# A change to a kernel

A Trainium2 kernel in raw Bass. Each change is traced through the code before it is run; then its result is given, and at the end why.

## The inputs

From the reference program:

~~~python
D_MODEL = 2048
BATCH = 1
SEQ = 256
DEPTH = 1
N_HEADS = 16
QK_NOPE_DIM = 128
QK_ROPE_DIM = 64
V_HEAD_DIM = 128
Q_LORA_RANK = 768
KV_LORA_RANK = 512
CONV_CHANNELS = D_MODEL
CONV_WIDTH = 31
CONV_PAD = CONV_WIDTH // 2
D_FF = 5632
ROPE_THETA = 10000.0
NORM_EPS = 1e-6
Q_BLOCK = 128
POS_OFFSET_MAX = 1024
COLS_CONV = 2 * CONV_CHANNELS
COLS_QDOWN = Q_LORA_RANK
COLS_KVDOWN = KV_LORA_RANK
COLS_KROPE = QK_ROPE_DIM
COLS_GATE_CONV = D_MODEL
COLS_GATE_MLA = D_MODEL
IN_COLS = COLS_CONV + COLS_QDOWN + COLS_KVDOWN + COLS_KROPE + COLS_GATE_CONV + COLS_GATE_MLA
IN_SPLITS = list(np.cumsum([COLS_CONV, COLS_QDOWN, COLS_KVDOWN, COLS_KROPE, COLS_GATE_CONV]).tolist())
kernel_name = "hybrid_conformer_mla_gated_encoder"
~~~

The reference program's inputs, by name, type and shape:

~~~text
x: float32 [1, 256, 2048]
positions: int32 [1, 256]
ffn1_norm_g: float32 [1, 2048]
ffn1_w_gate: float32 [1, 2048, 5632]
ffn1_w_up: float32 [1, 2048, 5632]
ffn1_w_down: float32 [1, 5632, 2048]
mix_norm_g: float32 [1, 2048]
w_in: float32 [1, 2048, 9536]
conv_w_dw: float32 [1, 31, 2048]
conv_b_dw: float32 [1, 2048]
conv_ln_g: float32 [1, 2048]
conv_ln_b: float32 [1, 2048]
conv_w_pw_out: float32 [1, 2048, 2048]
mla_q_norm_g: float32 [1, 768]
mla_w_uq: float32 [1, 768, 3072]
mla_kv_norm_g: float32 [1, 512]
mla_w_ukv: float32 [1, 512, 4096]
mla_w_o: float32 [1, 2048, 2048]
w_out: float32 [1, 2048, 2048]
ffn2_norm_g: float32 [1, 2048]
ffn2_w_gate: float32 [1, 2048, 5632]
ffn2_w_up: float32 [1, 2048, 5632]
ffn2_w_down: float32 [1, 5632, 2048]
final_norm_g: float32 [2048]
~~~

## The kernel

This version passes the check below. Parts that the changes do not touch are left out, as marked.

~~~python
from contextlib import ExitStack
import numpy as np
import concourse.bass as bass
from concourse import mybir
F32 = mybir.dt.float32
F32R = mybir.dt.float32r
I32 = mybir.dt.int32
ALU = mybir.AluOpType
ACT = mybir.ActivationFunctionType
AX = mybir.AxisListType
P = 128
T = 256
D = 2048
KT = D // P
D_FF = 5632
FT = D_FF // P
N_HEADS = 16
PAIRS = N_HEADS // 2
ROPE = 64
KV_RANK = 512
Q_RANK = 768
KVT = KV_RANK // P
QT = Q_RANK // P
TAPS = 31
# ... lines 25 to 28 left out
WIDE = 512
# ... lines 30 to 36 left out
class Group:
    def __init__(self, kind, stage, i, width, deep, u0):
        self.kind, self.stage, self.i, self.width, self.deep, self.u0 = kind, stage, i, width, deep, u0
        self.n = deep // DEEP
        self.last = u0 + self.n - 1
        self.pair = 0
        self.act_before = 0
        self.dve_before = 0
        self.turn = 0
        self.turns = 0
class Turn:
    def __init__(self, hi_before, lo_before, hi, lo):
# ... lines 49 to 55 stand in the diff
    def __init__(self):
        self.groups, self.turns, self.units = [], [], []
        self.u = self.acts = self.dves = self.his = self.los = 0
        for i in range(11):
            self.add("gate", "ffn1_up", i, WIDE, KT)
            self.add("up", "ffn1_up", i, WIDE, KT)
        for i in range(4):
            self.add("resid" , "ffn1_down", i, WIDE, FT)
        for i in range(4):
            self.add("glu_gate", "conv_in", i, WIDE, KT)
            self.add("glu", "conv_in", i, WIDE, KT)
        self.add("kv", "latents", 0, WIDE, KT)
# ... lines 68 to 74 stand in the diff
            self.add("sig_mla", "mla_gate", i, WIDE, KT)
        for i in range(2):
            self.add("qrope", "q_rope", i, WIDE, QT)
        self.heads = self.u
        for g in range(PAIRS):
# ... lines 80 to 86 stand in the diff
            self.add("mla", "mla_out", i, WIDE, KT)
        self.fore_turn = self.more_turns(8, 1, 0)
        self.back_turn = self.more_turns(8, 2, 0)
        for i in range(4):
            self.add("merge", "conv_out", i, WIDE, KT)
        for i in range(4):
            self.add("resid", "w_out", i, WIDE, KT)
        for i in range(11):
            self.add("gate", "ffn2_up", i, WIDE, KT)
            self.add("up", "ffn2_up", i, WIDE, KT)
        for i in range(4):
            self.add("final", "ffn2_down", i, WIDE, FT)
        self.ends = {g.last: n for n, g in enumerate(self.groups)}
        self.starts = {g.u0: n for n, g in enumerate(self.groups)}
        self.turn_at = {g.last + TURN_AFTER.get(g.kind, 2): n for n, g in enumerate(self.groups) if g.turns}
        pair = 0
        for n, g in enumerate(self.groups):
            if n == self.first_mla:
                pair = 0
            g.pair = pair
            pair = (pair + 1) % 3
    def add(self, kind, stage, i, width, deep):
        g = Group(kind, stage, i, width, deep, self.u)
        g.act_before, g.dve_before = self.acts, self.dves
        if kind in ON_ACT:
# ... lines 112 to 114 left out
        if kind in TURNS:
            n, hi, lo = TURNS[kind]
# ... lines 117 to 122 left out
    def more_turns(self, n, hi, lo):
        first = len(self.turns)
        for _ in range(n):
            self.turns.append(Turn(self.his, self.los, hi, lo))
            self.his += hi
            self.los += lo
        return first
# ... lines 130 to 133 left out
def encoder(nc, streams, xt_in, x_in, pos_in, gains_in, final_in, taps_in, const_in, freq_in, out):
    plan = Plan()
    groups, turns, units = plan.groups, plan.turns, plan.units
    n_units = len(units)
    H0 = plan.heads
    M0 = plan.at("mla_out")
    with ExitStack() as ctx:
        def sb(name, shape, dt=F32, stack=ctx):
            return stack.enter_context(nc.sbuf_tensor(name, shape, dt))
        def sem(name):
            return ctx.enter_context(nc.semaphore(name))
        raw = sb("raw", [P, SLOTS, UNIT])
        w_hi = sb("w_hi", [P, SLOTS, UNIT], F32R)
        w_lo = sb("w_lo", [P, SLOTS, UNIT], F32R)
        x = sb("x", [P, 2, D])
        h = sb("h", [P, KT, 2, T], F32R)
        identity = sb("identity", [P, P])
        gains = sb("gains", [P, 5 * KT + QT + KVT, 1])
        taps = sb("taps", [P, KT, TAPS + 1])
        pos_i = sb("pos_i", [P, 2], I32)
        pos_f = sb("pos_f", [P, 2])
        freq = sb("freq", [P, 2, ROPE])
        trig = sb("trig", [P, 2, 2, ROPE])
        sums = sb("sums", [P, 8, 2, 4])
# ... lines 158 to 163 left out
        rstd_q = sb("rstd_q", [P, 2])
        rstd_ln = sb("rstd_ln", [P, 2])
        neg_mean = sb("neg_mean", [P, 2])
        row_max = sb("row_max", [P, 2, 2])
        row_sum = sb("row_sum", [P, 2, 2])
# ... lines 169 to 175 stand in the diff
        laps = sb("laps", [P, 2, 2, ROPE], F32, outs)
        outs.close()
        prod = sb("prod", [P, 2, WIDE])
        opened = sb("opened", [P, 2, WIDE])
        conv_squares = opened[:, :, :].rearrange("p a b -> p (a b)")
        active = prod[:, :, :].rearrange("p a (b t) -> p (a b) t", b=2)
        sb("before_hidden", [P, 240])
        outs = ExitStack()
        hidden = sb("hidden", [P, FT, 2, T], F32R, outs)
        final_gain = sb("final_gain", [P, D], F32, outs)
        outs.close()
        outs = ExitStack()
        x0_squares = sb("x0_squares", [P, 2, D], F32, outs)
        sb("before_xt", [P, FT * 2 * T - KT * T - 2 * D], F32, outs)
        xt = sb("xt", [P, KT, T], F32, outs)
        outs.close()
        padded = sb("padded", [P, KT, T + 2 * PAD])
        conv = padded[:, :, PAD:PAD + T]
        sb("before_attn", [P, 32])
        outs = ExitStack()
# ... lines 196 to 205 stand in the diff
        cq_raw = sb("cq_raw", [P, 2, Q_RANK], F32, outs)
        kr = sb("kr", [P, 2, ROPE], F32, outs)
        kr_cos = sb("kr_cos", [P, 2, ROPE], F32, outs)
        kr_sin = sb("kr_sin", [P, 2, ROPE], F32, outs)
        k_rot = sb("k_rot", [P, 2, 2, ROPE], F32, outs)
        outs.close()
        sig_mla = sb("sig_mla", [P, 2, D])
        outs = ExitStack()
        conv_tok = sb("conv_tok", [P, 2, D], F32, outs)
# ... lines 215 to 224 stand in the diff
            gain[name] = gains[:, at:at + n, :]
            at += n
        bank = [ctx.enter_context(nc.psum_tensor(f"bank{n}", [P, WIDE], F32)) for n in range(6)]
        turned_bank = [ctx.enter_context(nc.psum_tensor(f"turned{n}", [P, WIDE], F32)) for n in range(2)]
        q_bank, k_bank, v_bank, out_bank = bank[0], bank[1], bank[2], bank[3]
# ... lines 230 to 234 left out
        xt_loaded = [sem(f"xt_loaded{j}") for j in range(KT // DEEP)]
# ... lines 236 to 241 left out
        unit_used = sem("unit_used")
# ... lines 243 to 245 left out
        turn_hi = sem("turn_hi")
        turn_lo = sem("turn_lo")
# ... lines 248 to 259 left out
        angle_step = sem("angle_step")
        angle_ready = sem("angle_ready")
        trig_ready = sem("trig_ready")
        cleared = sem("cleared")
        tap_made = sem("tap_made")
# ... lines 265 to 270 stand in the diff
        scores_ready = sem("scores_ready")
        max_step = sem("max_step")
        max_ready = sem("max_ready")
        exp_ready = sem("exp_ready")
        inv_ready = sem("inv_ready")
# ... lines 276 to 296 left out
        def turn_freed(n):
            t = turns[n]
            return (turn_lo, t.lo_before + t.lo) if t.lo else (turn_hi, t.hi_before + t.hi)
# ... lines 300 to 303 left out
        NEXT_GAIN = {"ffn1_down": "mix", "w_out": "ffn2"}
        FACTOR = {"ffn1_down": 0.5, "w_out": 1.0, "ffn2_down": 0.5}
        KV_END, Q_END = plan.stage("latents")[0].last, plan.stage("latents")[2].last
        MIX_END = plan.stage("ffn1_down")[-1].last
        FFN2_END = plan.stage("w_out")[-1].last
        D1 = plan.at("ffn1_down")
        TAIL = n_units - SLOTS
        HALF = D // 2
        BY_DVE = 1216
        X0_AT, OPEN_AT = 12, 16
        FORE, BACK = M0 + 6, M0 + 21
# ... lines 315 to 321 stand in the diff
            return t % 3 != 1
        def taps_made(n):
            return 4 * sum(by_scalar(m % TAPS) for m in range(n + 1))
        def taps_done(n):
# ... lines 326 to 329 left out
        def _(sp):
# ... lines 331 to 335 left out
            def load_xt(u):
                k = slice(DEEP * u, DEEP * (u + 1))
# ... lines 338 to 350 left out
            for u in range(KT // DEEP, n_units):
                if u == plan.at("ffn2_up") + 8:
                    sp.wait_ge(unit_used, plan.at("ffn2_up"))
                    sp.dma_start(final_gain[:, :], final_in).then_inc(final_loaded, 16)
                load(u)
                if X0_AT - 4 <= u < X0_AT:
                    cols = slice(WIDE * (u - X0_AT + 4), WIDE * (u - X0_AT + 5))
                    sp.dma_start(x[:, :, cols], x_in[:, :, cols]).then_inc(x_loaded, 16)
# ... lines 359 to 362 left out
            for n in range(2):
                cols = slice(BY_DVE // 2 * n, BY_DVE // 2 * (n + 1))
                sp.wait_ge(out_by_dve, n + 2)
                sp.dma_start(out[:, 1, cols], x[:, 1, cols]).then_inc(stored, 16)
            sp.wait_ge(stored, 80)
        @block.scalar
        def _(act):
            def round_unit(u):
# ... lines 371 to 373 left out
                if u >= SLOTS:
                    act.wait_ge(unit_used, u + 1 - SLOTS)
                act.activation(w_hi[:, j, 0:n], raw[:, j, 0:n], ACT.Copy).then_inc(hi_ready, 1)
# ... lines 377 to 380 left out
            def square(src, dst, acc, kept=1):
# ... lines 382 to 384 left out
                act.activation(dst, src, ACT.Square, accum_out=acc).then_inc(squared, 1)
            def finish(n):
                g = groups[n]
                cols = columns_of(g)
                if g.kind in ("gate", "glu_gate"):
                    func = ACT.Silu if g.kind == "gate" else ACT.Sigmoid
                    act.wait_ge(unit_used, g.last + 1)
# ... lines 392 to 398 left out
                elif g.kind in ("sig_conv", "sig_mla"):
                    dst = sig_conv if g.kind == "sig_conv" else sig_mla
                    act.wait_ge(unit_used, g.last + 1)
                    act.wait_ge(factor_ready, STAT["mix"])
                    if g.kind == "sig_mla":
                        act.wait_ge(turned, plan.k_turn + 1)
# ... lines 405 to 407 left out
                elif g.kind in ("resid", "final"):
                    stat = STAT[NEXT_STAT[g.stage]]
                    for tt in range(2):
                        act.wait_ge(by_dve, g.dve_before + tt + 1)
                        square(x[:, tt, cols], opened[:, tt, :], sums[:, stat, tt, g.i:g.i + 1])
                elif g.kind == "kv":
# ... lines 414 to 416 left out
                elif g.kind == "q1":
# ... lines 418 to 420 left out
            def take_turns(n):
                g = groups[n]
                for b in range(g.turns):
                    t = turned_bank[(g.turn + b) % 2]
# ... lines 425 to 432 stand in the diff
                        for r in range(2):
                            act.activation(dst[:, k + r, 0, :], pair[:, r, :], ACT.Copy,
# ... lines 435 to 442 stand in the diff
                    act.activation(c_q[:, 4 + r, 0, :], turned_bank[plan.q_turn % 2][:, r * T:(r + 1) * T], ACT.Copy,
                                   scale=gain["q"][:, 4 + r, :]).then_inc(turn_hi, 1)
                t = turned_bank[plan.k_turn % 2]
                act.wait_ge(turned, plan.k_turn + 1)
# ... lines 447 to 453 stand in the diff
                    return
                if t == 0:
                    g = plan.stage("conv_in")[2 * i + 1]
                    act.wait_ge(turn_hi, turns[g.turn + 1].hi_before + 1)
                    act.wait_ge(cleared, 4)
                    if n:
                        act.wait_ge(tap_done, taps_done(n - 1))
                    for r in range(4):
                        m = 4 * i + r
                        act.activation(conv_acc[:, r, :], padded[:, m, 0:T], ACT.Identity, scale=taps[:, m, 0:1],
# ... lines 464 to 480 left out
            def attend_scale(p):
                for j in range(2):
                    act.wait_ge(inv_ready, 2 * p + j + 1)
                    for q in range(2):
                        cols = slice(q * T, (q + 1) * T)
                        act.activation(probs[:, j, cols], probs[:, j, cols], ACT.Copy,
                                       scale=row_inv[:, j, q:q + 1]).then_inc(probs_ready, 1)
            def attend_turn(p):
                for j in range(2):
                    n = plan.probs_turn + 2 * p + j
                    act.wait_ge(turned, n + 1)
                    act.activation(probs_t[:, j, :], turned_bank[n % 2][:, :], ACT.Copy).then_inc(turn_hi, 1)
            def attend_out(p):
                act.wait_ge(value_summed, p + 1)
                if p == 4:
# ... lines 496 to 512 stand in the diff
                act.wait_ge(turned, t + 1)
                act.activation(conv_tok[:, tt, WIDE * i:WIDE * (i + 1)], turned_bank[t % 2][:, :], ACT.Copy,
                               accum_out=sums[:, 0, tt, i:i + 1]).then_inc(turn_hi, 1)
            def deviate(i):
# ... lines 517 to 522 left out
            def back(n):
# ... lines 524 to 527 left out
                for r in range(2):
                    k = 2 * n + r
                    act.activation(active[:, k % 4, :], turned_bank[t % 2][:, r * T:(r + 1) * T], ACT.Silu,
                                   scale=gain["ln_g"][:, k, :], bias=gain["ln_b"][:, k, :]).then_inc(turn_hi, 1)
            act.wait_ge(table_input, 1)
            act.activation(table[:, :], total[:, :], ACT.Copy).then_inc(table_loaded, 1)
            for u in range(n_units):
                s, part = (u - H0) // 4 - 1, (u - H0) % 4
                if part == 0 and 1 <= s <= PAIRS:
                    attend_exp(s - 1)
                if u == 0:
                    act.wait_ge(first_loaded, 16)
                    act.activation(w_hi[:, 0, 0:WIDE], raw[:, 0, 0:WIDE], ACT.Copy).then_inc(first_hi, 1)
                    act.wait_ge(gains_loaded, 16)
                if u < KT // DEEP:
                    act.wait_ge(xt_loaded[u], 16)
                    for k in range(DEEP * u, DEEP * (u + 1)):
                        act.activation(h[:, k, 0, :], xt[:, k, :], ACT.Copy, scale=gain["ffn1"][:, k, :]).then_inc(xt_hi, 1)
                if u == 0:
                    act.wait_ge(raw_loaded[0], 16)
                    act.activation(w_hi[:, 0, WIDE:UNIT], raw[:, 0, WIDE:UNIT], ACT.Copy).then_inc(hi_ready, 1)
# ... lines 549 to 570 left out
                    act.activation(trig[:, :, :, :].rearrange("p a b c -> p (a b c)"),
                                   trig[:, :, :, :].rearrange("p a b c -> p (a b c)"), ACT.Sin).then_inc(trig_ready, 1)
                for n in range(taps_due(u), taps_due(u + 1)):
                    make_tap(n)
                if part == 0 and 1 <= s <= PAIRS:
# ... lines 576 to 581 stand in the diff
                    keep_values(s)
                if part == 3 and 1 <= s <= PAIRS:
                    attend_turn(s - 1)
                if FORE <= u - AHEAD < FORE + 8:
                    fore(u - AHEAD - FORE)
# ... lines 587 to 602 left out
            for tt in range(2):
# ... lines 604 to 609 left out
                cols = slice((HALF, BY_DVE)[tt], D)
                act.activation(x[:, tt, cols], x[:, tt, cols], ACT.Copy, scale=rstd[:, tt:tt + 1]).then_inc(out_by_act, 1)
# ... lines 612 to 614 left out
        def _(pe):
            def multiply(dst, fixed, moving, first, last):
                fixed_hi, fixed_lo = fixed
                moving_hi, moving_lo = moving
                pe.matmul(dst, fixed_hi, moving_hi, start=first, stop=False)
                pe.matmul(dst, fixed_hi, moving_lo, start=False, stop=False)
                return pe.matmul(dst, fixed_lo, moving_hi, start=False, stop=last)
            def turn(n, src, first_column):
                if n > 1:
                    pe.wait_ge(*turn_freed(n - 2))
                for r in range(2):
                    for tt in range(2):
                        c = first_column + r * P
                        last = pe.transpose(turned_bank[n % 2][:, r * T + tt * P:r * T + (tt + 1) * P],
                                            src[:, tt, c:c + P], identity[:, :])
                last.then_inc(turned, 1)
# ... lines 631 to 648 left out
            def late_turns():
# ... lines 650 to 654 left out
                for tt in range(2):
                    last = pe.transpose(turned_bank[n % 2][:, tt * P:(tt + 1) * P],
# ... lines 657 to 678 left out
            def wait_stationary(g, k):
                if g.stage == "ffn1_up":
                    pe.wait_ge(xt_lo, k + 2)
                elif g.stage in ("ffn1_down", "ffn2_down"):
                    pe.wait_ge(turn_lo, low_turned(g.stage[:4] + "_up", ("up",), k))
                elif g.stage == "conv_in":
                    pe.wait_ge(turn_lo, low_turned("ffn1_down", ("resid",), k))
                elif g.stage == "q_rope":
                    t = turns[plan.q_turn]
                    pe.wait_ge(turn_lo, t.lo_before + t.lo)
# ... lines 689 to 692 left out
                elif g.stage == "w_out":
                    pe.wait_ge(turn_lo, low_turned("conv_out", ("merge",), k))
                elif g.stage == "ffn2_up":
                    pe.wait_ge(turn_lo, low_turned("w_out", ("resid",), k))
            def wide_unit(u, g):
# ... lines 698 to 703 left out
                for r in range(DEEP):
# ... lines 705 to 709 left out
                    for tt in range(2):
                        tokens = slice(tt * P, (tt + 1) * P)
                        last = multiply(banks(g)[tt][:, 0:w], (fixed[:, k, 0, tokens], fixed[:, k, 1, tokens]), moving,
                                        k == 0, k == g.deep - 1)
                last.then_inc(unit_used, 1)
            def last_units():
                g = groups[-1]
                for tt in range(2):
                    tokens = slice(tt * P, (tt + 1) * P)
                    for u in range(TAIL, n_units):
                        if tt == 0:
                            pe.wait_ge(lo_ready, u + 1)
                        for r in range(DEEP):
                            k = DEEP * (u - g.u0) + r
                            cols = slice(r * WIDE, (r + 1) * WIDE)
                            last = multiply(banks(g)[tt][:, :], (hidden[:, k, 0, tokens], hidden[:, k, 1, tokens]),
                                            (w_hi[:, u % SLOTS, cols], w_lo[:, u % SLOTS, cols]), False, k == g.deep - 1)
                        if tt == 1:
                            last.then_inc(unit_used, 1)
                    if tt == 0:
                        last.then_inc(first_tile_done, 1)
            def attend_scores(p):
# ... lines 732 to 738 stand in the diff
                    pe.wait_ge(*freed(groups[plan.first_mla - 3]))
                for j in range(2):
# ... lines 741 to 748 stand in the diff
                    n = plan.probs_turn + 2 * p + j
                    pe.wait_ge(*turn_freed(n - 2))
                    pe.wait_ge(probs_ready, 4 * p + 2 * j + 2)
                    for q in range(2):
                        for k in range(2):
                            last = pe.transpose(turned_bank[n % 2][:, k * T + q * P:k * T + (q + 1) * P],
                                                probs[:, j, q * T + k * P:q * T + (k + 1) * P], identity[:, :])
                    last.then_inc(turned, 1)
            def attend_values(p):
                pe.wait_ge(v_copied, p + 1)
                if p:
                    pe.wait_ge(head_hi, 2 * p)
                    pe.wait_ge(head_lo, 2 * p)
# ... lines 762 to 772 stand in the diff
                return w_hi[:, u % SLOTS, cols], w_lo[:, u % SLOTS, cols]
            def head_pair(s):
                u = H0 + 4 * s
                if s:
                    attend_scores(s - 1)
                pe.wait_ge(q_copied, s) if s else pe.wait_ge(*freed(groups[plan.first_mla - 2]))
                for j in range(2):
                    pe.wait_ge(lo_ready, u + j + 1)
                    for k in range(QT):
                        last = multiply(q_bank[:, j * T:(j + 1) * T], block_of(u + j, k),
                                        (c_q[:, k, 0, :], c_q[:, k, 1, :]), k == 0, k == QT - 1)
                    last.then_inc(unit_used, 1)
# ... lines 785 to 789 left out
                pe.wait_ge(k_copied, s) if s else pe.wait_ge(*freed(groups[plan.first_mla - 2]))
                for j in range(2):
                    for k in range(KVT):
                        last = multiply(k_bank[:, j * T:(j + 1) * T], block_of(u + 2, KVT * j + k),
                                        (c_kv[:, k, 0, :], c_kv[:, k, 1, :]), k == 0, k == KVT - 1)
                last.then_inc(unit_used, 1)
                pe.wait_ge(lo_ready, u + 4)
                pe.wait_ge(v_copied, s) if s else pe.wait_ge(*freed(groups[plan.first_mla - 1]))
                slot = (u + 3) % SLOTS
                for tt in range(2):
                    tokens = slice(tt * P, (tt + 1) * P)
                    for k in range(KVT):
                        cols = slice(2 * P * k, 2 * P * (k + 1))
                        last = multiply(v_bank[:, tt * T:(tt + 1) * T], (c_kv[:, k, 0, tokens], c_kv[:, k, 1, tokens]),
                                        (w_hi[:, slot, cols], w_lo[:, slot, cols]), k == 0, k == KVT - 1)
                last.then_inc(unit_used, 1)
# ... lines 806 to 810 left out
            def fore(n):
# ... lines 812 to 815 left out
                for r in range(4):
                    last = pe.transpose(turned_bank[t % 2][:, r * P:(r + 1) * P],
                                        conv[:, 4 * i + r, tt * P:(tt + 1) * P], identity[:, :])
                last.then_inc(turned, 1)
# ... lines 820 to 850 left out
        def _(dve):
# ... lines 852 to 888 left out
            def finish(n):
# ... lines 890 to 892 left out
                b, cols = banks(g), columns_of(g)
# ... lines 894 to 911 left out
                elif g.kind == "q0":
                    for tt in range(2):
                        dve.tensor_scalar(cq_raw[:, tt, 0:WIDE], b[tt][:, :], rstd[:, tt:tt + 1], None,
                                          ALU.mult).then_inc(by_dve, 1)
                elif g.kind == "q1":
                    n = Q_RANK - WIDE
                    for tt in range(2):
                        dve.tensor_scalar(kr[:, tt, :], b[tt][:, n:n + ROPE], rstd[:, tt:tt + 1], None,
                                          ALU.mult).then_inc(key_step, 1)
                        dve.tensor_scalar(cq_raw[:, tt, WIDE:Q_RANK], b[tt][:, 0:n], rstd[:, tt:tt + 1], None,
                                          ALU.mult).then_inc(by_dve, 1)
                elif g.kind == "qrope":
                    rotate_queries(g, b)
                elif g.kind == "mla":
                    for tt in range(2):
                        dve.tensor_tensor(sig_mla[:, tt, cols], b[tt][:, :], sig_mla[:, tt, cols],
                                          ALU.mult).then_inc(by_dve, 1)
                elif g.kind == "merge":
                    for tt in range(2):
                        dve.tensor_tensor(sig_conv[:, tt, cols], b[tt][:, :], sig_conv[:, tt, cols],
                                          ALU.mult).then_inc(by_dve, 1)
# ... lines 933 to 936 left out
            def rotate_queries(g, b):
# ... lines 938 to 941 left out
                for tt in range(2):
                    src, cosines, sines = heads_of(b[tt][:, :]), heads_of(prod[:, tt, :]), heads_of(opened[:, tt, :])
                    sin, cos = trig[:, tt, 0, :], trig[:, tt, 1, :]
                    dve.tensor_tensor(cosines, src, cos[:, None, :].to_broadcast((P, 8, ROPE)),
                                      ALU.mult).then_inc(query_step, 1)
                    dve.tensor_tensor(sines[:, :, 0:half], src[:, :, half:ROPE],
                                      sin[:, None, 0:half].to_broadcast((P, 8, half)), ALU.mult).then_inc(query_step, 1)
                    dve.tensor_tensor(sines[:, :, half:ROPE], src[:, :, 0:half],
                                      sin[:, None, half:ROPE].to_broadcast((P, 8, half)), ALU.mult).then_inc(by_dve, 1)
# ... lines 951 to 954 left out
            def rotate_keys():
                half = ROPE // 2
                dve.wait_ge(trig_ready, 1)
                dve.wait_ge(key_step, 2)
                dve.tensor_tensor(kr_cos[:, :, :], kr[:, :, :], trig[:, :, 1, :], ALU.mult).then_inc(key_step, 1)
                dve.tensor_tensor(kr_sin[:, :, 0:half], kr[:, :, half:ROPE], trig[:, :, 0, 0:half],
                                  ALU.mult).then_inc(key_step, 1)
                dve.tensor_tensor(kr_sin[:, :, half:ROPE], kr[:, :, 0:half], trig[:, :, 0, half:ROPE],
                                  ALU.mult).then_inc(key_step, 1)
# ... lines 964 to 966 left out
            def take_turns(n):
                g = groups[n]
                for b in range(g.turns):
                    t = turns[g.turn + b]
                    if not t.lo:
# ... lines 972 to 979 stand in the diff
                    else:
                        dst, col = {"kv": (c_kv, "kv"), "q1": (c_q, "q"), "resid": (h, NEXT_GAIN.get(g.stage))}[g.kind]
                        dve.wait_ge(turn_hi, t.hi_before + t.hi)
                        for r in range(2):
                            dve.scalar_tensor_tensor(out=dst[:, k + r, 1, :], in0=pair[:, r, :], scalar=gain[col][:, k + r, :],
                                                     in1=dst[:, k + r, 0, :], op0=ALU.mult,
                                                     op1=ALU.subtract).then_inc(turn_lo, 1)
            def take_late_turns():
                dve.wait_ge(turn_hi, turns[plan.q_turn].hi_before + 2)
                for r in range(2):
# ... lines 990 to 1000 stand in the diff
                dve.tensor_copy(pos_f[:, :], pos_i[:, :]).then_inc(pos_float, 1)
                dve.wait_ge(pos_float, 1)
                for tt in range(2):
                    dve.tensor_scalar(angle[:, tt, :, :], freq[:, :, :], pos_f[:, tt:tt + 1], None,
                                      ALU.mult).then_inc(angle_step, 1)
                dve.wait_ge(angle_step, 2)
                for n, shift in enumerate((0.0, 0.25)):
                    dve.tensor_scalar(laps[:, :, n, :], angle[:, :, n, :], 1.0 / (2.0 * np.pi), shift,
                                      ALU.mult, ALU.add).then_inc(angle_step, 1)
                dve.wait_ge(angle_step, 4)
                linked(dve.tensor_scalar(laps[:, :, :, :], laps[:, :, :, :], ROUNDER, ROUNDER, ALU.add, ALU.subtract))
            def reduced_angles():
                src = angle
                for c in TWO_PI_PARTS:
                    linked(dve.scalar_tensor_tensor(out=trig[:, :, :, :], in0=laps[:, :, :, :], scalar=-c,
                                                    in1=src[:, :, :, :], op0=ALU.mult, op1=ALU.add))
# ... lines 1017 to 1020 left out
            def take_tap(n):
# ... lines 1022 to 1024 left out
                if by_scalar(t):
# ... lines 1026 to 1028 left out
                    dst = conv[:, 4 * i:4 * i + 4, :] if t == TAPS - 1 else conv_acc
                    dve.tensor_tensor(dst, conv_acc, conv_prod[made % 2], ALU.add).then_inc(tap_done, 1)
# ... lines 1031 to 1033 left out
                for r in range(4):
                    m = 4 * i + r
                    dve.scalar_tensor_tensor(out=conv_acc[:, r, :], in0=padded[:, m, t:t + T], scalar=taps[:, m, t:t + 1],
                                             in1=conv_acc[:, r, :], op0=ALU.mult, op1=ALU.add).then_inc(tap_done, 1)
            def attend_max(p):
                for j in range(2):
                    dve.wait_ge(scores_ready, 2 * p + j + 1)
                    dve.tensor_reduce(row_inv[:, j, :], scores[j][:, :].rearrange("p (q k) -> p q k", q=2), AX.X,
                                      ALU.max).then_inc(max_step, 1)
                    dve.wait_ge(max_step, 2 * p + j + 1)
                    dve.tensor_scalar(row_max[:, j, :], row_inv[:, j, :], -SOFTMAX_SCALE, None,
                                      ALU.mult).then_inc(max_ready, 1)
            def attend_inv(p):
                for j in range(2):
# ... lines 1048 to 1058 stand in the diff
                    dve.tensor_tensor(attn[:, 2 * p + j, 1, :], out_bank[:, j * T:(j + 1) * T], attn[:, 2 * p + j, 0, :],
                                      ALU.subtract).then_inc(head_lo, 1)
            def mean_of_channels():
                last = turns[plan.fore_turn + 7]
                dve.wait_ge(turn_hi, last.hi_before + 1)
                linked(dve.tensor_reduce(total[:, :], sums[:, 0, :, :], AX.X, ALU.add))
                dve.tensor_scalar(neg_mean[:, :], total[:, :], -1.0 / D, None, ALU.mult).then_inc(mean_ready, 1)
            def scale_channels():
                dve.wait_ge(mean_ready, 1)
                for i in range(4):
                    for tt in range(2):
                        part = conv_tok[:, tt, WIDE * i:WIDE * (i + 1)]
                        dve.tensor_scalar(part, part, neg_mean[:, tt:tt + 1], rstd_ln[:, tt:tt + 1], ALU.add,
                                          ALU.mult).then_inc(ln_scaled, 1)
            def split_channels(n):
                t = turns[plan.back_turn + n]
                dve.wait_ge(turn_hi, t.hi_before + 2)
                two = active[:, 2 * (n % 2):2 * (n % 2) + 2, :]
                dve.tensor_scalar(h[:, 2 * n:2 * n + 2, 0, :], two, 1.0, None, ALU.mult).then_inc(ln_hi, 1)
                dve.wait_ge(ln_hi, n + 1)
                dve.tensor_tensor(h[:, 2 * n:2 * n + 2, 1, :], two, h[:, 2 * n:2 * n + 2, 0, :],
                                  ALU.subtract).then_inc(ln_lo, 1)
            dve.memset(total[:, :], 0.0).then_inc(table_input, 1)
            dve.wait_ge(gains_loaded, 16)
            for u in range(n_units):
                s, part = (u - H0) // 4 - 1, (u - H0) % 4
                if u < KT // DEEP:
                    for k in range(DEEP * u, DEEP * (u + 1)):
                        dve.wait_ge(xt_hi, k + 1)
                        dve.scalar_tensor_tensor(out=h[:, k, 1, :], in0=xt[:, k, :], scalar=gain["ffn1"][:, k, :],
                                                 in1=h[:, k, 0, :], op0=ALU.mult, op1=ALU.subtract).then_inc(xt_lo, 1)
                        if k == 0:
                            dve.wait_ge(first_hi, 1)
                            dve.tensor_tensor(w_lo[:, 0, 0:WIDE], raw[:, 0, 0:WIDE], w_hi[:, 0, 0:WIDE],
                                              ALU.subtract).then_inc(first_lo, 1)
                if part == 0 and 1 <= s <= PAIRS:
                    attend_max(s - 1)
                if u == 0:
                    dve.wait_ge(hi_ready, 1)
                    dve.tensor_tensor(w_lo[:, 0, WIDE:UNIT], raw[:, 0, WIDE:UNIT], w_hi[:, 0, WIDE:UNIT],
                                      ALU.subtract).then_inc(lo_ready, 1)
# ... lines 1100 to 1117 left out
                for name, end, parts, dim, dst in (("mix", MIX_END, 4, D, rstd), ("kv", KV_END, 1, KV_RANK, rstd_kv),
# ... lines 1119 to 1121 left out
                    if u == end + AHEAD + 1:
                        factor(name, dst)
                if u == KV_END + AHEAD + 1:
                    for tt in range(2):
                        dve.tensor_scalar(prod[:, tt, :], prod[:, tt, :], rstd_kv[:, tt:tt + 1], None,
                                          ALU.mult).then_inc(scaled, 1)
                if u == Q_END + AHEAD:
                    rotate_keys()
                if u == Q_END + AHEAD + 1:
                    for tt in range(2):
                        dve.tensor_scalar(cq_raw[:, tt, :], cq_raw[:, tt, :], rstd_q[:, tt:tt + 1], None,
                                          ALU.mult).then_inc(scaled, 1)
                for n in range(taps_due(u - 1), taps_due(u)):
                    take_tap(n)
                if part == 0 and 1 <= s <= PAIRS:
                    attend_inv(s - 1)
                if part == 1 and 0 <= s < PAIRS:
# ... lines 1139 to 1144 stand in the diff
                    variance("ln", 4, D)
                if u == FORE + AHEAD + 12:
                    factor("ln", rstd_ln)
                    scale_channels()
                if BACK <= u - AHEAD < BACK + 8:
                    split_channels(u - AHEAD - BACK)
                for g in plan.stage("ffn2_down")[:3]:
                    if u == g.last + 8:
                        dve.wait_ge(final_loaded, 16)
                        dve.wait_ge(squared, SQUARED["ffn2"] + 2 * (g.i + 1))
                        for tt in range(2):
                            part_of_x = x[:, tt, columns_of(g)]
                            dve.scalar_tensor_tensor(out=part_of_x, in0=part_of_x, scalar=-0.5, in1=final_gain[:, columns_of(g)],
                                                     op0=ALU.mult, op1=ALU.mult).then_inc(gained, 1)
            g = groups[-1]
            for tt in range(2):
                n = STAT["final"] + tt
                one = slice(tt, tt + 1)
                dve.wait_ge(*((first_tile_done, 1), (unit_used, n_units))[tt])
                part_of_x = x[:, tt, columns_of(g)]
                dve.scalar_tensor_tensor(out=prod[:, tt, :], in0=banks(g)[tt][:, :], scalar=FACTOR[g.stage], in1=part_of_x,
                                         op0=ALU.mult, op1=ALU.add).then_inc(by_dve, 1)
                dve.wait_ge(by_dve, g.dve_before + tt + 1)
                dve.scalar_tensor_tensor(out=part_of_x, in0=prod[:, tt, :], scalar=-0.5, in1=final_gain[:, columns_of(g)],
                                         op0=ALU.mult, op1=ALU.mult).then_inc(gained, 1)
                dve.wait_ge(squared, SQUARED["final"] - 1 + tt)
                linked(dve.tensor_reduce(total[:, one], sums[:, STAT["final"], tt, :], AX.X, ALU.add))
                dve.tensor_scalar(var[:, one], total[:, one], 1.0 / D, EPS, ALU.mult, ALU.add).then_inc(var_ready, 1)
# ... lines 1173 to 1176 left out
                dve.scalar_tensor_tensor(out=rstd[:, one], in0=root[:, one], scalar=-3.0, in1=rstd[:, one],
                                         op0=ALU.add, op1=ALU.mult).then_inc(factor_ready, 1)
                dve.wait_ge(factor_ready, n)
                dve.wait_ge(gained, 7 + tt)
                for cols in ((slice(0, HALF),), (slice(0, BY_DVE // 2), slice(BY_DVE // 2, BY_DVE)))[tt]:
                    dve.tensor_scalar(x[:, tt, cols], x[:, tt, cols], rstd[:, one], None, ALU.mult).then_inc(out_by_dve, 1)
# ... lines 1183 to 1203 left out
def kernel(**inputs):
# ... lines 1205 to 1210 left out
    conv_a, conv_g, q_down, kv_down, k_rope, gate_conv, gate_mla = (
# ... lines 1212 to 1222 left out
        "q_rope": column_groups(query_rope),
# ... lines 1224 to 1245 left out
    rows = np.stack([inverse * np.where(place < half, -1.0, 1.0), inverse], 0).astype(np.float32)
# ... lines 1247 to 1260 left out
~~~

## The check

Each version is built for the chip and then run in the instruction-level simulator with its race detector on. The run must end, and the outputs must be finite and agree with the reference within bounds. A version can fail by a data race, a semaphore race, a deadlock, NaN or inf, wrong values, a read of memory that it has not written, or a refusal by the build. The simulator fills memory that was never written with NaN and refuses most reads of bytes that still belong to an earlier tile. The race detector takes semaphore waits and drains, with what follows from them, as order. Queue order serves between TensorE's matmuls and transposes, except in the row-tile case below; on another engine it does not order a compute instruction's write after an earlier compute instruction's read, whatever the distance. It also counts as data races, when nothing orders them, two engines on one PSUM bank and 32-partition quadrant, reads included; two matmuls from different row tiles of one tiling mode into one bank and quadrant; and two Pool instructions in which different Q7 cores both read or both write the same 16 partitions, the cores being counted from each operand's start partition. A wait on an engine's compute instruction covers its earlier compute instructions. Most reads of SBUF or PSUM bytes last written under another tensor's name are refused, padding included.

## Change 1, to the kernel above

~~~diff
--- before.py
+++ after.py
@@ -49,7 +49,7 @@
         self.hi_before, self.lo_before, self.hi, self.lo = hi_before, lo_before, hi, lo
 ON_ACT = ("gate", "glu_gate", "sig_conv", "sig_mla")
 TURNS = {"up": (2, 1, 1), "resid": (2, 2, 2), "glu": (2, 1, 0), "kv": (2, 2, 2), "q1": (2, 2, 2),
-         "qrope": (2, 1, 0), "merge": (2, 1, 1)}
+         "qrope": (2, 1, 1), "merge": (2, 1, 1)}
 TURN_AFTER = {"kv": 4, "q1": 5}
 LATE_TURN_AFTER = 11
 class Plan:
@@ -68,7 +68,7 @@
         self.add("q0", "latents", 1, WIDE, KT)
         self.add("q1", "latents", 2, Q_RANK - WIDE + ROPE, KT)
         self.q_turn = self.more_turns(1, 2, 2)
-        self.k_turn = self.more_turns(1, 2, 0)
+        self.k_turn = self.more_turns(1, 2, 2)
         for i in range(4):
             self.add("sig_conv", "conv_gate", i, WIDE, KT)
         for i in range(4):
@@ -80,7 +80,7 @@
             self.units += [("heads", 4 * g, QT * P), ("heads", 4 * g + 1, QT * P),
                            ("heads", 4 * g + 2, 2 * KVT * P), ("heads", 4 * g + 3, 2 * KVT * P)]
         self.u += 4 * PAIRS
-        self.probs_turn = self.more_turns(2 * PAIRS, 1, 0)
+        self.probs_turn = self.more_turns(2 * PAIRS, 1, 1)
         self.acts_of_heads, self.dves_of_heads = self.acts, self.dves
         self.first_mla = len(self.groups)
         for i in range(4):
@@ -169,7 +169,7 @@
         row_inv = sb("row_inv", [P, 2, 2])
         outs = ExitStack()
         probs = sb("probs", [P, 2, 2 * T], F32, outs)
-        probs_t = sb("probs_t", [P, 2, 2 * T], F32, outs)
+        probs_t = sb("probs_t", [P, 2, 2 * T], F32R, outs)
         outs.close()
         outs = ExitStack()
         angle = sb("angle", [P, 2, 2, ROPE], F32, outs)
@@ -196,10 +196,17 @@
         attn = sb("attn", [P, KT, 2, T], F32R, outs)
         outs.close()
         outs = ExitStack()
-        q_rope = sb("q_rope", [P, PAIRS, 4, T], F32, outs)
+        scratch = sb("scratch", [P, PAIRS, 4, T], F32, outs)
         outs.close()
-        conv_acc = q_rope[:, 4:8, 1, :]
-        conv_prod = (q_rope[:, 4:8, 2, :], q_rope[:, 4:8, 3, :])
+        conv_acc = scratch[:, 4:8, 1, :]
+        conv_prod = (scratch[:, 4:8, 2, :], scratch[:, 4:8, 3, :])
+        outs = ExitStack()
+        q_rope = sb("q_rope", [P, PAIRS, 2, T], F32R, outs)
+        k_rope = sb("k_rope", [P, 2, 2, T], F32R, outs)
+        q_nope = sb("q_nope", [P, 2, 2, T], F32R, outs)
+        k_nope = sb("k_nope", [P, 2, 2, T], F32R, outs)
+        probs_lo = sb("probs_lo", [P, 2, 2 * T], F32R, outs)
+        outs.close()
         merged = sb("merged", [P, KT, 2, T], F32R)
         sig_conv = sb("sig_conv", [P, 2, D])
         outs = ExitStack()
@@ -215,10 +222,7 @@
         outs.close()
         c_kv = sb("c_kv", [P, KVT, 2, T], F32R)
         c_q = sb("c_q", [P, QT, 2, T], F32R)
-        k_rope = sb("k_rope", [P, 2, T])
-        q_nope = sb("q_nope", [P, 2, T])
-        k_nope = sb("k_nope", [P, 2, T])
-        value = sb("value", [P, 2, 2, 2 * P])
+        value = sb("value", [P, 2, 2, 2, 2 * P], F32R)
         gain = {}
         at = 0
         for name, n in (("ffn1", KT), ("mix", KT), ("ffn2", KT), ("ln_g", KT), ("ln_b", KT), ("q", QT), ("kv", KVT)):
@@ -265,6 +269,9 @@
         tap_done = sem("tap_done")
         key_step = sem("key_step")
         query_step = sem("query_step")
+        q_hi = sem("q_hi")
+        k_hi = sem("k_hi")
+        v_hi = sem("v_hi")
         q_copied = sem("q_copied")
         k_copied = sem("k_copied")
         v_copied = sem("v_copied")
@@ -315,7 +322,7 @@
         CONV0, QR0 = plan.at("conv_in") + 22, plan.at("q_rope")
         N_TAPS = 4 * TAPS
         def taps_due(u):
-            n = int(0.85 * max(0, min(u, QR0) - CONV0)) + max(0, u - H0 - 4)
+            n = int(0.85 * max(0, min(u, QR0) - CONV0)) + int(0.65 * max(0, u - H0 - 4))
             open_groups = sum(u >= g.last + 7 for g in plan.stage("conv_in") if g.kind == "glu")
             return min(n, TAPS * open_groups, N_TAPS)
         def by_scalar(t):
@@ -425,8 +432,8 @@
                     act.wait_ge(turned, g.turn + b + 1)
                     pair = t[:, :].rearrange("p (b t) -> p b t", b=2)
                     k = 2 * b + (0 if g.kind in ("kv", "q1") else 4 * g.i)
-                    if g.kind in ("up", "merge"):
-                        dst = hidden if g.kind == "up" else merged
+                    if g.kind in ("up", "merge", "qrope"):
+                        dst = {"up": hidden, "merge": merged, "qrope": q_rope}[g.kind]
                         act.activation(dst[:, k:k + 2, 0, :], pair, ACT.Copy).then_inc(turn_hi, 1)
                     elif g.kind in ("resid", "kv", "q1"):
                         dst, col = {"kv": (c_kv, "kv"), "q1": (c_q, "q"), "resid": (h, NEXT_GAIN.get(g.stage))}[g.kind]
@@ -435,8 +442,6 @@
                                            scale=gain[col][:, k + r, :]).then_inc(turn_hi, 1)
                     elif g.kind == "glu":
                         act.activation(conv[:, k:k + 2, :], pair, ACT.Copy).then_inc(turn_hi, 1)
-                    elif g.kind == "qrope":
-                        act.activation(q_rope[:, k:k + 2, 0, :], pair, ACT.Copy).then_inc(turn_hi, 1)
             def take_late_turns():
                 act.wait_ge(turned, plan.q_turn + 1)
                 for r in range(2):
@@ -447,7 +452,7 @@
                 act.wait_ge(cleared, 4)
                 for j in range(2):
                     rows = slice(ROPE * j, ROPE * (j + 1))
-                    act.activation(k_rope[rows, j, :], t[rows, 0:T], ACT.Copy).then_inc(turn_hi, 1)
+                    act.activation(k_rope[rows, j, 0, :], t[rows, 0:T], ACT.Copy).then_inc(turn_hi, 1)
             def make_tap(n):
                 i, t = n // TAPS, n % TAPS
                 if not by_scalar(t):
@@ -496,17 +501,21 @@
                     act.wait_ge(tap_done, CONV_DONE)
                 for j in range(2):
                     act.activation(attn[:, 2 * p + j, 0, :], out_bank[:, j * T:(j + 1) * T], ACT.Copy).then_inc(head_hi, 1)
+            def keep_queries(s):
+                act.wait_ge(unit_used, H0 + 4 * s + 2)
+                if s:
+                    act.wait_ge(scores_ready, 2 * s)
+                act.activation(q_nope[:, :, 0, :], q_bank[:, :].rearrange("p (j t) -> p j t", j=2), ACT.Copy).then_inc(q_hi, 1)
             def keep_keys(s):
                 act.wait_ge(unit_used, H0 + 4 * s + 3)
                 if s:
                     act.wait_ge(scores_ready, 2 * s)
-                act.activation(k_nope[:, :, :].rearrange("p j t -> p (j t)"), k_bank[:, :], ACT.Copy).then_inc(k_copied, 1)
+                act.activation(k_nope[:, :, 0, :], k_bank[:, :].rearrange("p (j t) -> p j t", j=2), ACT.Copy).then_inc(k_hi, 1)
             def keep_values(s):
                 act.wait_ge(unit_used, H0 + 4 * s + 4)
                 if s > 1:
                     act.wait_ge(value_summed, s - 1)
-                act.activation(value[:, s % 2, :, :].rearrange("p k d -> p (k d)"), v_bank[:, :],
-                               ACT.Copy).then_inc(v_copied, 1)
+                act.activation(value[:, s % 2, 0, :, :].rearrange("p k d -> p (k d)"), v_bank[:, :], ACT.Copy).then_inc(v_hi, 1)
             def fore(n):
                 i, tt = n // 2, n % 2
                 t = plan.fore_turn + n
@@ -576,6 +585,8 @@
                     attend_scale(s - 1)
                 if (s == PAIRS + 1 and part == 0) or (2 <= s <= PAIRS and part == 1):
                     attend_out(s - 2)
+                if part == 1 and 0 <= s < PAIRS:
+                    keep_queries(s)
                 if part == 2 and 0 <= s < PAIRS:
                     keep_keys(s)
                 if part == 3 and 0 <= s < PAIRS:
@@ -732,7 +743,7 @@
                 pe.wait_ge(q_copied, p + 1)
                 pe.wait_ge(k_copied, p + 1)
                 g = plan.stage("q_rope")[p // 4]
-                pe.wait_ge(turn_hi, turns[g.turn + p % 4 // 2].hi_before + 1)
+                pe.wait_ge(turn_lo, turns[g.turn + p % 4 // 2].lo_before + 1)
                 if p:
                     pe.wait_ge(exp_ready, 4 * p)
                 else:
@@ -741,8 +752,10 @@
                     for q in range(2):
                         cols = slice(q * P, (q + 1) * P)
                         dst = scores[j][:, q * T:(q + 1) * T]
-                        pe.matmul(dst, q_nope[:, j, cols], k_nope[:, j, :], start=True, stop=False)
-                        last = pe.matmul(dst, q_rope[:, p, 0, cols], k_rope[:, j, :], start=False, stop=True)
+                        multiply(dst, (q_nope[:, j, 0, cols], q_nope[:, j, 1, cols]),
+                                 (k_nope[:, j, 0, :], k_nope[:, j, 1, :]), True, False)
+                        last = multiply(dst, (q_rope[:, p, 0, cols], q_rope[:, p, 1, cols]),
+                                        (k_rope[:, j, 0, :], k_rope[:, j, 1, :]), False, True)
                     last.then_inc(scores_ready, 1)
             def attend_turn(p):
                 for j in range(2):
@@ -762,11 +775,13 @@
                 else:
                     pe.wait_ge(*freed(groups[plan.first_mla - 1]))
                 t = turns[plan.probs_turn + 2 * p + 1]
-                pe.wait_ge(turn_hi, t.hi_before + 1)
+                pe.wait_ge(turn_lo, t.lo_before + 1)
                 for j in range(2):
                     for k in range(2):
-                        last = pe.matmul(out_bank[:, j * T:(j + 1) * T], value[:, p % 2, k, j * P:(j + 1) * P],
-                                         probs_t[:, j, k * T:(k + 1) * T], start=(k == 0), stop=(k == 1))
+                        dims, keys = slice(j * P, (j + 1) * P), slice(k * T, (k + 1) * T)
+                        last = multiply(out_bank[:, j * T:(j + 1) * T],
+                                        (value[:, p % 2, 0, k, dims], value[:, p % 2, 1, k, dims]),
+                                        (probs_t[:, j, keys], probs_lo[:, j, keys]), k == 0, k == 1)
                 last.then_inc(value_summed, 1)
             def block_of(u, k):
                 cols = slice(k * P, (k + 1) * P)
@@ -972,8 +987,8 @@
                         return
                     pair = turned_bank[(g.turn + b) % 2][:, :].rearrange("p (b t) -> p b t", b=2)
                     k = 2 * b + (0 if g.kind in ("kv", "q1") else 4 * g.i)
-                    if g.kind in ("up", "merge"):
-                        dst = hidden if g.kind == "up" else merged
+                    if g.kind in ("up", "merge", "qrope"):
+                        dst = {"up": hidden, "merge": merged, "qrope": q_rope}[g.kind]
                         dve.wait_ge(turn_hi, t.hi_before + 1)
                         dve.tensor_tensor(dst[:, k:k + 2, 1, :], pair, dst[:, k:k + 2, 0, :],
                                           ALU.subtract).then_inc(turn_lo, 1)
@@ -990,11 +1005,16 @@
                     dve.scalar_tensor_tensor(out=c_q[:, 4 + r, 1, :], in0=turned_bank[plan.q_turn % 2][:, r * T:(r + 1) * T],
                                              scalar=gain["q"][:, 4 + r, :], in1=c_q[:, 4 + r, 0, :], op0=ALU.mult,
                                              op1=ALU.subtract).then_inc(turn_lo, 1)
+                dve.wait_ge(turn_hi, turns[plan.k_turn].hi_before + 2)
+                for j in range(2):
+                    rows = slice(ROPE * j, ROPE * (j + 1))
+                    dve.tensor_tensor(k_rope[rows, j, 1, :], turned_bank[plan.k_turn % 2][rows, 0:T], k_rope[rows, j, 0, :],
+                                      ALU.subtract).then_inc(turn_lo, 1)
             def clear_once():
                 dve.memset(padded[:, :, 0:PAD], 0.0).then_inc(cleared, 1)
                 dve.memset(padded[:, :, PAD + T:T + 2 * PAD], 0.0).then_inc(cleared, 1)
-                dve.memset(k_rope[ROPE:P, 0, :], 0.0).then_inc(cleared, 1)
-                dve.memset(k_rope[0:ROPE, 1, :], 0.0).then_inc(cleared, 1)
+                dve.memset(k_rope[ROPE:P, 0, :, :].bitcast(F32), 0.0).then_inc(cleared, 1)
+                dve.memset(k_rope[0:ROPE, 1, :, :].bitcast(F32), 0.0).then_inc(cleared, 1)
             def laps_of_angles():
                 dve.wait_ge(small_loaded, 64)
                 dve.wait_ge(turned, plan.stage("ffn1_up")[-1].turn + 2)
@@ -1048,11 +1068,23 @@
                     dve.wait_ge(exp_ready, 4 * p + 2 * j + 2)
                     dve.reciprocal(row_inv[:, j, :], row_sum[:, j, :]).then_inc(inv_ready, 1)
             def keep_queries(s):
-                dve.wait_ge(unit_used, H0 + 4 * s + 2)
-                if s:
-                    dve.wait_ge(scores_ready, 2 * s)
-                dve.tensor_scalar(q_nope[:, :, :].rearrange("p j t -> p (j t)"), q_bank[:, :], 1.0, None,
-                                  ALU.mult).then_inc(q_copied, 1)
+                dve.wait_ge(q_hi, s + 1)
+                dve.tensor_tensor(q_nope[:, :, 1, :], q_bank[:, :].rearrange("p (j t) -> p j t", j=2), q_nope[:, :, 0, :],
+                                  ALU.subtract).then_inc(q_copied, 1)
+            def keep_keys(s):
+                dve.wait_ge(k_hi, s + 1)
+                dve.tensor_tensor(k_nope[:, :, 1, :], k_bank[:, :].rearrange("p (j t) -> p j t", j=2), k_nope[:, :, 0, :],
+                                  ALU.subtract).then_inc(k_copied, 1)
+            def keep_values(s):
+                dve.wait_ge(v_hi, s + 1)
+                hi, lo = (value[:, s % 2, part, :, :].rearrange("p k d -> p (k d)") for part in range(2))
+                dve.tensor_tensor(lo, v_bank[:, :], hi, ALU.subtract).then_inc(v_copied, 1)
+            def attend_turn(p):
+                for j in range(2):
+                    n = plan.probs_turn + 2 * p + j
+                    dve.wait_ge(turn_hi, turns[n].hi_before + 1)
+                    dve.tensor_tensor(probs_lo[:, j, :], turned_bank[n % 2][:, :], probs_t[:, j, :],
+                                      ALU.subtract).then_inc(turn_lo, 1)
             def split_heads(p):
                 dve.wait_ge(head_hi, 2 * p + 2)
                 for j in range(2):
@@ -1139,6 +1171,12 @@
                     keep_queries(s)
                 if (s == PAIRS + 1 and part == 0) or (2 <= s <= PAIRS and part == 1):
                     split_heads(s - 2)
+                if part == 2 and 0 <= s < PAIRS:
+                    keep_keys(s)
+                if part == 3 and 0 <= s < PAIRS:
+                    keep_values(s)
+                if part == 3 and 1 <= s <= PAIRS:
+                    attend_turn(s - 1)
                 if u == FORE + AHEAD + 8:
                     mean_of_channels()
                 if u == FORE + AHEAD + 11:
~~~

### Trace

1. Hunks in order.
- `TURNS`: qrope turns become (1, 1). `k_turn` becomes (2, 2) and the probs turns (1, 1). `turn_freed` then uses `turn_lo` for these.
- `probs_t` becomes F32R at the same size.
- `q_rope` is renamed `scratch`. `conv_acc` and `conv_prod` now view `scratch`. After its close, a new stack holds `q_rope`, `k_rope`, `q_nope`, `k_nope`, `probs_lo`.
- The old `k_rope`, `q_nope`, `k_nope` at the end go. `value` gains a hi/lo dimension in F32R.
- Semaphores `q_hi`, `k_hi`, `v_hi` are added.
- `taps_due` slows to 0.65 in the heads.
- ScalarE: qrope turns go through the first branch, `k_rope` gets a part index, `keep_queries` is new, and `keep_keys`/`keep_values` write the high part.
- TensorE: the scores and values become three-term products that wait on `turn_lo`.
- VectorE: low parts of `q_rope`, `k_rope`, `q_nope`, `k_nope`, `value` and `probs_lo`. The memsets are bitcast.

2. Turn counts. For qrope, b runs 0..1 and i 0..1, so k = 4i+2b gives 0, 2, 4, 6. Each turn makes one `turn_hi` and one `turn_lo` increment, which matches (2, 1, 1). `k_turn` has two ScalarE increments (j = 0, 1) and two VectorE ones. A probs turn has one of each. The declarations agree.

3. Does the VectorE read of `turned_bank` race with the ScalarE read of that bank? Each low subtraction waits on its high count, for example `dve.wait_ge(turn_hi, turns[plan.k_turn].hi_before + 2)`. Reuse by `turn` waits on `turn_lo` through `turn_freed`. Closed for the printed turns.

4. q, k and v banks. ScalarE waits on `unit_used`, H0+2 at s=0, H0+4s+2 later. VectorE waits on `q_hi` s+1 and then increments `q_copied`, for which TensorE waits before rewriting the bank. ScalarE and VectorE reads of one bank are in sequence. For `q_nope`, `act.wait_ge(scores_ready, 2 * s)` orders the overwrite after the previous scores. No fault in this chain taken alone.

5. Operands. Each subtraction has one PSUM input and one SBUF input, and only one tensor input from PSUM is the Trainium skill's limit (PSUM page). The k_rope rows for j=1 start at partition 64 on both sides. The products pair F32R with F32R. Legal as printed.

6. Addresses of the new stack. The file opens tensors on `outs`, closes it and opens the next at the same base. `before_xt`, sized `FT * 2 * T - KT * T - 2 * D`, only makes sense if `xt` is to end exactly where `hidden` ends, so reuse of the base is what the layout relies on. With base 0 at `attn`:
- `attn`: 16*2*256*4 = 32768 bytes, pair p at 4096p.
- `scratch`: 8*4*1024 = 32768 bytes, block m at 4096m.
- `q_rope`: 8*2*1024 = 16384 bytes, 0..16384.
- `k_rope`: 4096 bytes, 16384..20480.
- `q_nope`: 20480..24576.
- `k_nope`: 24576..28672.
- `probs_lo`: 28672..32768.

7. Addresses of the convolution views. `conv_acc = scratch[:, 4:8, 1, :]` has r=0 at 16384+1024 = 17408..18432, r=1 at 21504, r=2 at 25600, r=3 at 29696. `conv_prod` takes rows 2 and 3: for r=0, 18432..19456 and 19456..20480. So `conv_acc` r=0 is exactly `k_rope[:, 0, 1, :]`, and `conv_prod[0]` r=0 is exactly `k_rope[:, 1, 0, :]`. `q_nope[:, 0, 1, :]` is `conv_acc` r=1. Before the change `k_rope` and `q_nope` had bytes of their own.

8. Are the lifetimes apart? `taps_due` starts at `CONV0 = plan.at("conv_in") + 22` and goes on to QR0. With DEEP = 2 (`UNIT` as two WIDE blocks, 8 units for a KT group), that span is 42 units of conv_in, 24 of latents, 32 and 32 of gates: 130 units, int(0.85*130) = 110 of 124 taps. The rest come in the heads: 14 taps at 0.65 need u - H0 - 4 = 22, so the last is due near H0+26, in s=5. The late turn that fills `k_rope` comes after q1 by `LATE_TURN_AFTER = 11` units, in the gate stages, in the middle of the taps. The lifetimes overlap.

9. The late turn. VectorE writes `k_rope[rows, j, 1, :]` for j=0 on partitions 0..63, over the live accumulator r=0. Its only wait is `turn_hi` at hi_before+2. The preceding tap's `scalar_tensor_tensor` or add has read and written `conv_acc` and signals `tap_done`; the late turn has no wait on `tap_done`. Can ScalarE's chain supply that order? ScalarE's `take_late_turns` waits on `turned` and `cleared` as printed, and its tap work runs ahead of VectorE's: it makes `taps_due(u)..taps_due(u + 1)` where VectorE takes `taps_due(u - 1)..taps_due(u)`. A wait it made for product reuse cannot cover the newest tap. VectorE queue order does not order a write after an earlier read in this check.

10. ScalarE likewise writes `k_rope[64:128, 1, 0, :]` over `conv_prod[0]` r=0, where a product made ahead may be waiting for VectorE's add. No `tap_done` wait stands beside that write. The lines inside `make_tap` that guard the two products are partly left out, but they precede products, not this write.

11. In the heads TensorE reads `k_rope[:, 0, 1, :]` in `attend_scores` while VectorE taps write `conv_acc` r=0 on the same bytes until s=5. TensorE waits on `q_copied`, `k_copied`, `turn_lo`, `exp_ready`; VectorE's taps wait on tap counts. Nothing printed orders them both ways. A second race, and the key data is destroyed besides.

12. `attn` against the new `q_rope`. `attend_out(1)` at s=3, part 1 writes the high halves in 4096..8192, which is `q_rope` pairs 2 and 3. `attend_scores(3)` reads pair 3 at the start of s=4. The old four-row block kept pair p inside its own 4096 bytes; the packed one does not. That read meets bytes written under `attn`. At p=4 `attn` covers all of `k_rope` as well.

13. A next tap after step 9 would also read `conv_acc` bytes last written as `k_rope`, which is a refused read. It stands behind the unordered write in program order.

14. Weighing. The buffers laid over live convolution scratch are certain faults. The first meeting is at the late key turn, where writes under `k_rope` are not ordered against the taps' accesses. The refused reads of steps 12 and 13 follow. The forecast is a data race, with a read of another tensor's bytes as the nearest alternative.

Verdict before the run: it fails with a data race (chance of passing: 3 in 100).

### Result

The version failed with a data race.

~~~text
RaceCondition: Single-core race (core 0)
WRITE(k_rope) without proper synchronization with prior op WRITE(scratch) which is Activation instruction #670, but this WRITE is only synchronized with Activation instructions through #663.
Prior Instruction I-3286 : ACT Activation wait:S[tap_done]>=125 out=[dt.float32@scratch_set+4608:[[8192, 128], [1, 256]]] in=[dt.float32@padded_set+2293:[[4576, 128], [1, 256]], 0, dt.float32@taps_set+261:[[512, 128], [1, 1]], 0] func=ActivationFunctionType.Copy  update:S[tap_made]++1
Current Instruction I-3299 : ACT Activation out=[dt.float32r@k_rope_set+66048:[[1024, 64], [1, 256]]] in=[dt.float32@turned1_set+32768:[[512, 64], [1, 256]], 0, 1, 0] func=ActivationFunctionType.Copy  update:S[turn_hi]++1
~~~

## Trying a fix

Steps 7 and 10 found this. ACT #670 writes `conv_prod[0]` r=0 at `scratch+4608`; the late turn's write at `k_rope+66048` (partition 64, j=1, part 0) hits the same bytes, ordered only through #663. `q_nope` and `attn` repeat the slip, so every buffer of that stack needs bytes whose lifetime is apart.

~~~diff
--- before.py
+++ after.py
@@ -201,11 +201,8 @@
         conv_acc = scratch[:, 4:8, 1, :]
         conv_prod = (scratch[:, 4:8, 2, :], scratch[:, 4:8, 3, :])
-        outs = ExitStack()
-        q_rope = sb("q_rope", [P, PAIRS, 2, T], F32R, outs)
-        k_rope = sb("k_rope", [P, 2, 2, T], F32R, outs)
-        q_nope = sb("q_nope", [P, 2, 2, T], F32R, outs)
-        k_nope = sb("k_nope", [P, 2, 2, T], F32R, outs)
-        probs_lo = sb("probs_lo", [P, 2, 2 * T], F32R, outs)
-        outs.close()
+        q_nope = h[:, 0:2, :, :]
+        k_nope = h[:, 2:4, :, :]
+        q_rope = h[:, 4:12, :, :]
+        value = h[:, 12:16, :, :].rearrange("p (s a) k d -> p s a k d", s=2)
         merged = sb("merged", [P, KT, 2, T], F32R)
         sig_conv = sb("sig_conv", [P, 2, D])
@@ -223,5 +220,6 @@
         c_kv = sb("c_kv", [P, KVT, 2, T], F32R)
         c_q = sb("c_q", [P, QT, 2, T], F32R)
-        value = sb("value", [P, 2, 2, 2, 2 * P], F32R)
+        k_rope = sb("k_rope", [P, 2, 2, T], F32R)
+        probs_lo = sb("probs_lo", [P, 2, 2 * T], F32R)
         gain = {}
         at = 0
~~~

`k_rope` and `probs_lo` get their own 8192 bytes, the size that `value` gives up. The other buffers fill all sixteen blocks of `h`, idle from the end of `mla_gate` until `split_channels`. Waits on `turned` and `unit_used` put their first writes behind the gate matmuls. The main risks are a left-out use of `h` in the heads, the five-dimensional view, and a hidden fault in the new head schedule. Chance of passing: 77 in 100.

The patched version passed the check.

The run confirms that the repaired layout passes, and it was not run on a chip. The patch cures the fault by removing the overlap and adds no wait. It gives up the separate names: four buffers are now views of `h`, so a stale read among them would not be refused as another tensor's bytes. That `h` is idle in the heads rests partly on left-out lines. No run tested the `attn` overlap alone.

## Why change 1 failed

The deciding rule is the checker's, in its message: an Activation write needs synchronization with an earlier Activation write to the same bytes. In the passing kernel before the change, a separate `k_rope = sb("k_rope", [P, 2, T])` protected this write.

A chip would be harmed (not run). ScalarE is strict FIFO, by the Trainium skill's engine pages, so these two writes alone may keep order. But later taps rewrite `conv_acc` r=0, which is `k_rope[:, 0, 1, :]`, and the products rewrite `k_rope[:, 1, 0, :]`. The taps due before the heads do so before the first `attend_scores` reads those bytes.

The trace in hindsight. Steps 7 and 10 decided it: step 7 found the two views equal, and step 10 named the unordered ScalarE write. The message also supports step 6's shared base, since both of its offsets meet at byte 18432. Step 14's "first meeting" is right only as the first unordered one: the trace did not follow the zeros that `clear_once` writes to `k_rope`. ScalarE waits for them with `act.wait_ge(cleared, 4)` before the first tap, and the taps then overwrite part of them in order. The recount holds: 42+24+32+32 = 130 units, 110 taps, 14 left, and int(0.65·22) = 14. Step 8 inferred `DEEP`, and step 10 partly rested on left-out lines of `make_tap`. Steps 9, 11, 12 and 13 name further faults that the message does not test. The patched version has none of those overlaps, since `q_rope` and `k_rope` no longer share bytes with `attn` or `scratch`.

To carry over. When a change moves buffers into a region reused through closed stacks, compute each new tensor's byte range against every tensor and view of that region, here `attn`, `conv_acc` and `conv_prod` among them. Where ranges meet, compare the first and last accesses of both to the shared bytes, writes included: the lifetimes of those bytes must not overlap, and a wait or drain, or what follows from them, must order the last access of one before the first write of the other.
